# A change to a kernel

A Trainium2 kernel in Tile for eight cores. Each change is traced through the code before it is run; then its result is given, and at the end why.

## The inputs

From the reference program:

~~~python
D_MODEL = 2048
BATCH = 1
SEQ = 512
DEPTH = 1
CTX_LEN = 256
GRID_W = 64
EPS = 1e-6
MIX_W = D_MODEL
HY_W = D_MODEL // 4
MLA_HEADS = 8
MLA_DN = 128
MLA_DR = 64
MLA_DV = 128
MLA_W = MLA_HEADS * MLA_DV
Q_RANK = D_MODEL // 4
KV_RANK = D_MODEL // 8
POOL_W = D_MODEL // 4
POOL_WINDOWS = (2, 4, 8, 16)
N_POOL_GROUPS = len(POOL_WINDOWS)
POOL_GROUP = POOL_W // N_POOL_GROUPS
SHORT_CONV = 3
FILTER_EMB = 33
FILTER_BANDS = (FILTER_EMB - 1) // 2
FILTER_HIDDEN = 64
DECAY_TARGET = 1e-2
FAST_DECAY = 0.3
SLOW_DECAY = 1.5
ROPE_BASE = 10000.0
Q_BLOCK = 128
ATTN_SCALE = (MLA_DN + MLA_DR) ** -0.5
OFF_HY = 0
OFF_HY_G = OFF_HY + 3 * HY_W
OFF_Q = OFF_HY_G + HY_W
OFF_KV = OFF_Q + Q_RANK
OFF_KR = OFF_KV + KV_RANK
OFF_MLA_G = OFF_KR + MLA_DR
OFF_POOL = OFF_MLA_G + MLA_W
OFF_POOL_G = OFF_POOL + POOL_W
N_IN = OFF_POOL_G + POOL_W
kernel_name = "hybrid_hyena_mla_pool_prefix_dit"
~~~

The reference program's inputs, by name, type and shape, before any split over the cores:

~~~text
x: bfloat16 [1, 512, 2048]
c: bfloat16 [1, 2048]
ctx: bfloat16 [1, 256, 2048]
c_ctx: bfloat16 [2048]
norm_g: bfloat16 [1, 2048]
w_ada: bfloat16 [1, 2048, 6144]
b_ada: bfloat16 [1, 6144]
w_in: bfloat16 [1, 2048, 4928]
hy_conv_w: bfloat16 [1, 3, 1536]
hy_conv_b: bfloat16 [1, 1536]
hf_w1: bfloat16 [1, 33, 64]
hf_b1: bfloat16 [1, 64]
hf_freq: bfloat16 [1, 64]
hf_w2: bfloat16 [1, 64, 64]
hf_b2: bfloat16 [1, 64]
hf_w3: bfloat16 [1, 64, 2048]
hy_bias: bfloat16 [1, 2, 512]
q_norm_g: bfloat16 [1, 512]
w_uq: bfloat16 [1, 512, 1536]
kv_norm_g: bfloat16 [1, 256]
w_ukv: bfloat16 [1, 256, 2048]
w_pool: bfloat16 [1, 4, 128, 128]
pool_scale: bfloat16 [1, 512]
w_out: bfloat16 [1, 2048, 2048]
final_norm_g: bfloat16 [2048]
~~~

## The kernel

This version passes the check below. Parts that the changes do not touch are left out, as marked.

~~~python
import math
import numpy as np
import ml_dtypes
from concourse import mybir
import concourse.bass as bass
from concourse.masks import make_identity
BF = mybir.dt.bfloat16
F32 = mybir.dt.float32
F32R = mybir.dt.float32r
ALU = mybir.AluOpType
ACT = mybir.ActivationFunctionType
AX = mybir.AxisListType
# ... lines 13 to 32 left out
def _consts():
# ... lines 34 to 38 left out
    dft = np.stack([tiles(np.cos(ang)), tiles(np.sin(ang))], axis=1).astype(bf)
    phi = np.pi * (n + 0.5) / 1024
    ph = np.stack([np.cos(phi), np.sin(phi), -np.sin(phi)], 0).reshape(3, 4, 128).transpose(2, 0, 1)
    ph = np.ascontiguousarray(ph).astype(np.float32)
# ... lines 43 to 67 left out
    krt = np.zeros((8, 96, 64), np.float32)
    krt[:, 64:, :32] = 1.0
    for r in range(8):
        krt[r, :64, :32] = c[64 * r:64 * r + 64]
        krt[r, :64, 32:] = s[64 * r:64 * r + 64]
    sel = np.zeros((4, 96), np.float32)
    sel[0:2, 0:64] = 1.0
    sel[2:4, 64:96] = 1.0
    return dict(dft=dft, ph=ph, feats=feats, decay=decay, band=band, cs_q=cs_q, krt=krt, sel=sel)
class Mem:
# ... lines 78 to 82 left out
    def tile(self, shape, dt, name):
        n = mybir.dt.size(dt)
        for d in shape[1:]:
            n *= d
        n = -(-n // self.UNIT)
        best, off = None, 0
        while off + n <= self.LIMIT:
            late, hit = 0, None
            for u in range(off, off + n):
                f = self.freed[u]
                if f is None:
                    hit = u
                    break
                late = max(late, f)
            if hit is not None:
                off = hit + 1
                continue
            if best is None or late < best[0]:
                best = (late, off)
                if late == 0:
                    break
            off += 1 if n < 64 else 16
        assert best, (name, n * self.UNIT)
        off = best[1]
        self.freed[off:off + n] = [None] * n
        t = self.pool.tile(shape, dt, name=name, offset=off * self.UNIT)
        self.at[id(t)] = (off, n, t)
        return t
    def free(self, *tiles):
        self.clock += 1
        for t in tiles:
            off, n, _ = self.at.pop(id(t))
            self.freed[off:off + n] = [self.clock] * n
def kernel(tc, ins, outs):
    nc = tc.nc
    K = {k: nc.inline_tensor(v, name=f"cst_{k}") for k, v in _consts().items()}
    with nc.allow_non_contiguous_dma(reason="column slices"), \
            tc.sbuf_pool(name="sb", bufs=1) as sbp, tc.sbuf_pool(name="wk", bufs=2) as wk, \
            tc.psum_pool(name="pp", bufs=4) as pp, tc.psum_pool(name="ps2", bufs=2) as pp2:
        sb = Mem(sbp)
# ... lines 123 to 125 left out
        qall = sb.tile([128, 4, 512], F32R, name="qall")
# ... lines 127 to 129 left out
        shared = [modall[:], xall[:], kvall[:], qall[:], hpall[:]] + [m[:] for m in mlall] + [o[:] for o in oall]
        with tc.collective(replica_groups=G, shared_outs=shared, sems=14) as cc:
            with tc.manual_schedule():
                _body(tc, nc, ins, outs, K, cc, sb, wk, pp, pp2, modall, xall, kvall, qall, hpall, mlall, oall)
def _body(tc, nc, ins, outs, K, cc, sb, wk, pp, pp2, modall, xall, kvall, qall, hpall, mlall, oall):
    V, S, P, T = nc.vector, nc.scalar, nc.gpsimd, nc.tensor
# ... lines 136 to 138 left out
    pida = nc.scalar.partition_id()
    pidp = nc.gpsimd.partition_id()
    def h2v(ap):
        return ap.rearrange("p (h t) -> p h t", h=2)
    def ps(shape, dt=F32, name="ps"):
        return pp.tile(shape, dt, name=name, tag="ps")
# ... lines 145 to 149 left out
    def token(i):
        return P.memset(tok[0:1, i:i + 1], 0.0)
    W = ins["w_in"]
    wsrc = ins["w_ada"][0]
    LO, HI, ALLP = slice(0, 64), slice(64, 128), slice(0, 128)
    p64 = bass.ds(pid * 64, 64)
    bulk = []
    def pace(d, *after):
        for a in after:
            tc.add_manual_dep(d.ins, a.ins.name, SYNC, reason="paced load")
        return d
    def big(out, src, *after):
        d = nc.sync.dma_start(out=out, in_=src)
        bulk.append(d)
        pace(d, *bulk[-1 - DEPTH:-DEPTH], *after)
        return d
    def small(eng, shape, src, name, dt=BF):
        t = sb.tile(shape, dt, name=name)
        eng.dma_start(out=t[:], in_=src)
        return t
    def wcols(t, o, off, n, *after):
        big(t[:, :, o:o + n], W[0, :, bass.ds(pid * n + off, n)].rearrange("(k p) c -> p k c", p=128), *after)
    def whalf(t, off, h, *after):
        big(t[:, 8 * h:8 * h + 8], W[0, 1024 * h:1024 * h + 1024, off].rearrange("(k p) c -> p k c", p=128), *after)
    idb = sb.tile([128, 128], BF, name="idb")
    make_identity(nc, idb[:])
    onef = sb.tile([128, 128], F32, name="onef")
    V.memset(onef[:], 1.0)
    oneb = sb.tile([128, 128], BF, name="oneb")
    V.memset(oneb[:], 1.0)
    nhalf = sb.tile([128, 4], F32, name="nhalf")
    V.memset(nhalf[:], -0.5)
    idf = sb.tile([128, 128], F32, name="idf")
    V.tensor_copy(out=idf[:], in_=idb[:])
    def rsqrt(out, in_, scale, n):
# ... lines 185 to 187 left out
        V.tensor_scalar(out=tv, in0=in_, scalar1=scale, scalar2=EPS, op0=ALU.mult, op1=ALU.add)
        P.tensor_tensor(out=out, in0=tv, in1=nhalf[0:p, 0:n], op=ALU.pow)
# ... lines 190 to 192 left out
    def wload(t, o, off, n, h, *after):
        big(t[:, 8 * h:8 * h + 8, o:o + n], W[0, 1024 * h:1024 * h + 1024, bass.ds(pid * n + off, n)].rearrange("(k p) c -> p k c", p=128), *after)
    cvec = sb.tile([128, 2, 16], BF, name="cvec")
    S.dma_start(out=cvec[:, 0], in_=ins["c"][0].rearrange("(p k) -> p k", k=16))
    S.dma_start(out=cvec[:, 1], in_=ins["c_ctx"][:].rearrange("(p k) -> p k", k=16))
    own = sb.tile([96, 2048], BF, name="own")
    nc.sync.dma_start(out=own[0:64], in_=ins["x"][0, p64, :])
    wada = sb.tile([128, 16, 512], BF, name="wada")
    wads = []
    for part in range(2):
        for h in range(2):
            wad = nc.sync.dma_start(out=wada[:, 8 * h:8 * h + 8, 256 * part:256 * part + 256],
                              in_=wsrc[:, bass.ds(pid * 256 + 2048 * part, 256)].rearrange("(p k) n -> p k n", k=16)[:, 8 * h:8 * h + 8])
            wads.append(wad)
    nc.sync.dma_start(out=own[64:96], in_=ins["ctx"][0])
    wkv = sb.tile([128, 16, 320], BF, name="wkv")
    kvl = []
    for h in range(2):
        kvl.append(nc.sync.dma_start(out=wkv[:, 8 * h:8 * h + 8], in_=W[0, 1024 * h:1024 * h + 1024, 2560:2880].rearrange("(k p) c -> p k c", p=128)))
    hfw1 = small(S, [33, 64], ins["hf_w1"][0], "hfw1")
    hfw2 = small(S, [64, 64], ins["hf_w2"][0], "hfw2")
    feats = small(S, [33, 512], K["feats"][:, :], "feats", F32)
# ... lines 215 to 229 stand in the diff
    cb = ins["hy_conv_b"].rearrange("k (g c) -> k g c", c=512)
    P.dma_start(out=prmB[0:3].rearrange("k (g c) -> k g c", g=2), in_=cw[:, 0:2, bass.ds(pidp * 64, 64)])
    P.dma_start(out=prmB[3:4].rearrange("k (g c) -> k g c", g=2), in_=cb[:, 0:2, bass.ds(pidp * 64, 64)])
    P.dma_start(out=prmB[4:7, 64:128], in_=cw[:, 2, bass.ds(pidp * 64, 64)])
    P.dma_start(out=prmB[7:8, 64:128], in_=cb[:, 2, bass.ds(pidp * 64, 64)])
    P.dma_start(out=prmB[4:5, 0:64], in_=ins["pool_scale"][:, :])
    junk = sb.tile([96, 2048], BF, name="junk")
    ss_o = sb.tile([96, 1], F32, name="ss_o")
    r_o = sb.tile([96, 1], F32, name="r_o")
    ownT = sb.tile([128, 16, 64], BF, name="ownT")
    for h in range(2):
        po = ps([128, 8, 64], BF, name="po")
        for k in range(8):
            T.transpose(po[:, k], own[0:64, 128 * (8 * h + k):128 * (8 * h + k) + 128], idb[0:64, 0:64])
        V.tensor_copy(out=ownT[:, 8 * h:8 * h + 8], in_=po[:])
    ce = sb.tile([128, 2, 16], F32, name="ce")
    S.activation(out=ce[:], in_=cvec[:], func=ACT.Silu)
    S.activation(out=junk[0:64], in_=own[0:64], func=ACT.Square, accum_out=ss_o[0:64])
    cs4 = sb.tile([128, 2, 2, 16], BF, name="cs4")
    V.tensor_copy(out=cs4[:, 0], in_=ce[:])
    V.tensor_tensor(out=cs4[:, 1], in0=ce[:], in1=cs4[:, 0], op=ALU.subtract)
    w1f = sb.tile([33, 64], F32, name="w1f")
    w2f = sb.tile([64, 64], F32, name="w2f")
    V.tensor_copy(out=w1f[:], in_=hfw1[:])
    V.tensor_copy(out=w2f[:], in_=hfw2[:])
    fp = sb.tile([64, 3], F32, name="fp")
    V.tensor_copy(out=fp[:], in_=prmF[:])
# ... lines 257 to 267 stand in the diff
        V.tensor_scalar(out=a[:], in0=pin, scalar1=fp[:, bcol:bcol + 1], scalar2=fr[:, 0:1], op0=ALU.add, op1=ALU.mult)
        V.tensor_scalar(out=b[:], in0=a[:], scalar1=MAGIC, scalar2=MAGIC, op0=ALU.add, op1=ALU.subtract)
        V.tensor_tensor(out=a[:], in0=a[:], in1=b[:], op=ALU.subtract)
        S.activation(out=out, in_=a[:], func=ACT.Sin, scale=2 * math.pi)
    h1 = sb.tile([64, 512], F32, name="h1")
    h2 = sb.tile([64, 512], BF, name="h2")
    p1 = ps([64, 512], name="p1")
# ... lines 275 to 288 stand in the diff
            T.matmul(modp[:, ct], lhsT=wada[:, kk, 128 * ct:128 * ct + 128], rhs=cs4[:, :, :, kk].rearrange("p a b -> p (a b)"),
                     start=kk == 0, stop=kk == 15)
    m1 = sb.tile([128, 4, 4], F32, name="m1")
    V.tensor_copy(out=m1[:], in_=modp[:])
    m2 = sb.tile([128, 4, 2], F32, name="m2")
    V.tensor_tensor(out=m2[:], in0=m1[:, :, 0:2], in1=m1[:, :, 2:4], op=ALU.add)
    V.tensor_tensor(out=m2[:], in0=m2[:], in1=prA[:, 0:4].unsqueeze(2).to_broadcast([128, 4, 2]), op=ALU.add)
    mv = msg[:, 0:8].rearrange("p (j f) -> p j f", j=2)
    V.scalar_tensor_tensor(out=mv[:, :, 0:2], in0=m2[:, 2:4], scalar=1.0, in1=prA[:, 4:6].unsqueeze(2).to_broadcast([128, 2, 2]),
                           op0=ALU.add, op1=ALU.mult)
# ... lines 299 to 304 stand in the diff
    decay = small(P, [128, 4, 64], K["decay"][bass.ds(pidp, 1)].rearrange("a p j c -> (a p) j c"), "decay", F32)
    S.activation(out=junk[64:96], in_=own[64:96], func=ACT.Square, accum_out=ss_o[64:96])
    ctxT = sb.tile([128, 16, 32], BF, name="ctxT")
    poc = ps([128, 16, 32], BF, name="poc")
# ... lines 309 to 315 stand in the diff
    for h in range(2):
        wload(wA, 0, 0, 64, h, [sent, xsent][h])
        wload(wA, 64, 512, 64, h)
    wC = sb.tile([128, 16, 128], BF, name="wC")
    for h in range(2):
        wload(wC, 0, 2048, 64, h)
    for h in range(2):
        wload(wC, 64, 1536, 64, h)
    wukv = sb.tile([128, 2, 256], BF, name="wukv")
    big(wukv[:], ins["w_ukv"][0].rearrange("(k p) c -> p k c", p=128))
    wuq = sb.tile([128, 4, 192], BF, name="wuq")
    big(wuq[:], ins["w_uq"][0].rearrange("(p j) c -> p j c", j=4))
    dft = sb.tile([128, 2, 4, 512], BF, name="dft")
    for i in range(2):
        big(dft[:, i], K["dft"][:, i])
    wB = sb.tile([128, 16, 128], BF, name="wB")
    wcols(wB, 0, 4416, 64)
# ... lines 333 to 346 stand in the diff
    hk = sb.tile([128, 16, 96], F32, name="hk")
    hh = sb.tile([128, 16, 100], BF, name="hh")
    hl = sb.tile([128, 16, 100], BF, name="hl")
    shv = mod[:, :, 2:4]
    hh4 = hh[:, :, 96:100].rearrange("p k (a b) -> p k a b", b=2)
    V.memset(hl[:, :, 96:100], 0.0)
    pkv = ps([100, 320], name="pkv")
    def kv_scale(q):
        kq = slice(4 * q, 4 * q + 4)
        V.tensor_tensor(out=hk[:, kq, 0:64], in0=ownT[:, kq], in1=mod[:, kq, 0:1].to_broadcast([128, 4, 64]), op=ALU.mult)
        V.tensor_tensor(out=hk[:, kq, 64:96], in0=ctxT[:, kq], in1=mod[:, kq, 1:2].to_broadcast([128, 4, 32]), op=ALU.mult)
        S.copy(out=hh[:, kq, 0:96], in_=hk[:, kq])
    def kv_low(q):
        kq = slice(4 * q, 4 * q + 4)
        V.tensor_tensor(out=hl[:, kq, 0:96], in0=hk[:, kq], in1=hh[:, kq, 0:96], op=ALU.subtract)
    def kv_mm(q):
        for w, first, last in ((hh, q == 0, False), (hl, False, q == 3)):
            for k in range(4 * q, 4 * q + 4):
                T.matmul(pkv[:], lhsT=w[:, k], rhs=wkv[:, k], start=first and k == 0, stop=last and k == 15)
    kv_scale(0)
    V.tensor_copy(out=hh4[:, :, :, 0], in_=shv)
    V.tensor_tensor(out=hh4[:, :, :, 1], in0=shv, in1=hh4[:, :, :, 0], op=ALU.subtract)
    for q in range(4):
        if q < 3:
            kv_scale(q + 1)
        kv_low(q)
    S.copy(out=rbc[:].rearrange("p (r t) -> p r t", r=8), in_=modall[:, :, 8:72])
# ... lines 374 to 380 stand in the diff
    shw = sb.tile([100, 320], F32R, name="shw")
    ub = sb.tile([96, 320], F32, name="ub")
    ukv = sb.tile([96, 320], F32, name="ukv")
    ss_k = sb.tile([96, 1], F32, name="ss_k")
    r_k = sb.tile([96, 1], F32, name="r_k")
    kvr = sb.tile([96, 384], F32, name="kvr")
    kc = sb.tile([96, 2, 32], F32, name="kc")
    kss = sb.tile([96, 2, 32], F32, name="kss")
    skv = sb.tile([128, 3, 96], F32R, name="skv")
    pkb = ps([96, 320], name="pkb")
# ... lines 391 to 397 stand in the diff
            hi = xall[:, :, k, :].rearrange("p (h r) t -> p h r t", h=2)
            if eng is S:
                S.mul(out=ho, in_=hi, mul=mod[:, k, 0:1])
# ... lines 401 to 407 stand in the diff
    modulate(V, 5, 6)
    modulate(S, 7)
    modulate(V, 8, 9)
    modulate(S, 10)
    modulate(V, 11, 12)
    modulate(S, 13)
    modulate(V, 14, 15)
    bs = sb.tile([128, 4], F32, name="bs")
    def cols(w, mids={}):
        pc = pp2.tile([128, 2, 512], F32, name="pc", tag="sc")
        for k in range(16):
            if k in mids:
                mids[k]()
            T.matmul(pc[:, 0, 0:258], lhsT=w[:, k], rhs=hT[:, k, 0, 0:258], start=k == 0, stop=k == 15)
            T.matmul(pc[:, 1, 0:256], lhsT=w[:, k], rhs=hT[:, k, 1, 0:256], start=k == 0, stop=k == 15)
        return pc
    def bsum(i, pc):
        V.tensor_reduce(out=bs[:, i:i + 1], in_=pc[:, 0, 256:258], axis=AX.X, op=ALU.add)
    def silu_gate(pc, p, i, name, dt, tanh=False):
        t = sb.tile([128, 512], F32, name=name + "_u")
        V.tensor_tensor(out=h2v(t[p]), in0=pc[p, :, 0:256], in1=rb2[p], op=ALU.mult)
        g = sb.tile([128, 512], dt, name=name)
        if tanh:
            V.tensor_scalar(out=t[p], in0=t[p], scalar1=bs[p, i:i + 1], scalar2=0.5, op0=ALU.add, op1=ALU.mult)
            th = sb.tile([128, 512], F32, name=name + "_t")
            S.activation(out=th[p], in_=t[p], func=ACT.Tanh)
            V.scalar_tensor_tensor(out=g[p], in0=th[p], scalar=1.0, in1=t[p], op0=ALU.add, op1=ALU.mult)
            sb.free(th)
        else:
            S.activation(out=g[p], in_=t[p], func=ACT.Silu, bias=bs[p, i:i + 1])
        sb.free(t)
        return g
    def conv_in(pc, i, p, c0, out):
        up_ = sb.tile([128, 514], F32, name=f"upad{i}")
        V.memset(up_[p, 0:1], 0.0)
        V.memset(up_[p, 513:514], 0.0)
        V.tensor_tensor(out=h2v(up_[p, 1:513]), in0=pc[p, :, 0:256], in1=rb2[p], op=ALU.mult)
        V.tensor_scalar(out=up_[p, 1:513], in0=up_[p, 1:513], scalar1=bs[p, i:i + 1], scalar2=None, op0=ALU.add)
        S.activation(out=out[p], in_=up_[p, 0:512], func=ACT.Identity, scale=prB[p, c0:c0 + 1], bias=prB[p, c0 + 3:c0 + 4])
        return up_
    def conv_tap(up_, j, p, c0, out):
        V.scalar_tensor_tensor(out=out[p], in0=up_[p, j:j + 512], scalar=prB[p, c0 + j:c0 + j + 1], in1=out[p], op0=ALU.mult, op1=ALU.add)
    kf = sb.tile([128, 4, 2, 2, 64], F32, name="kf")
    sqk = sb.tile([128, 4, 2, 2, 64], BF, name="sqk")
    ab = sb.tile([128, 4, 2, 2, 64], BF, name="ab")
    p3s = []
    def mid_a():
        for h in range(2):
            p3 = ps([128, 2, 256], name="p3")
# ... lines 457 to 463 stand in the diff
    V.tensor_tensor(out=kc[:], in0=kin, in1=krt[:, 0:32].unsqueeze(1).to_broadcast([96, 2, 32]), op=ALU.mult)
    V.tensor_tensor(out=kss[:], in0=kin, in1=krt[:, 32:64].unsqueeze(1).to_broadcast([96, 2, 32]), op=ALU.mult)
    V.tensor_tensor(out=kvr[:, 256:288], in0=kc[:, 0], in1=kss[:, 1], op=ALU.subtract)
    V.tensor_tensor(out=kvr[:, 288:320], in0=kc[:, 1], in1=kss[:, 0], op=ALU.add)
    sb.free(hk, hl, ctxT, wkv, h1, ownT)
    wq32 = sb.tile([128, 16, 64], F32, name="wq32")
    wqp = sb.tile([128, 16, 128], BF, name="wqp")
    P.tensor_tensor(out=wq32[:], in0=wC[:, :, 0:64], in1=mod[:, :, 0:1].to_broadcast([128, 16, 64]), op=ALU.mult)
    rsqrt(r_k[:], ss_k[:], 1.0 / 256, 1)
    V.tensor_copy(out=kvr[:, 320:384], in_=kvr[:, 256:320])
    def taps(h):
        js = slice(2 * h, 2 * h + 2)
        for j in range(2):
            V.tensor_tensor(out=kf[:, 2 * h + j].rearrange("p o d c -> p (o d) c"), in0=p3s[h][:, j].rearrange("p (e c) -> p e c", c=64),
                            in1=decay[:, 2 * h + j:2 * h + j + 1].to_broadcast([128, 4, 64]), op=ALU.mult)
        if h == 0:
            V.memset(kf[0:1, 0, :, 1], 0.0)
    taps(0)
    taps(1)
    V.tensor_scalar(out=kvr[:, 0:256], in0=ukv[:, 0:256], scalar1=r_k[:, 0:1], scalar2=None, op0=ALU.mult)
    pkt = ps([128, 3, 96], name="pkt")
    pn1 = ps([128, 1], name="pn1")
    def mid_c1():
        for i in range(3):
            T.transpose(pkt[:, i], kvr[:, 128 * i:128 * i + 128], idf[0:96, 0:96])
        S.copy(out=skv[:], in_=pkt[:])
        gather(kvall[:], skv[:], s_kv, "R p j f -> S p R j f")
    def mid_c2():
        for i in range(8):
# ... lines 493 to 510 stand in the diff
        P.tensor_tensor(out=ab[:, js, 1], in0=kf[:, js, :, 0], in1=kf[:, js, :, 1], op=ALU.subtract)
    rn1 = sb.tile([128, 1], F32, name="rn1")
    rsqrt(rn1[:], pn1[:], 1.0, 1)
    dgn = sb.tile([128, 128], F32, name="dgn")
    V.tensor_scalar(out=dgn[:], in0=idf[:], scalar1=rn1[:, 0:1], scalar2=2.0 / 1024, op0=ALU.mult, op1=ALU.mult)
    fold = sb.tile([128, 64], F32R, name="fold")
    V.tensor_tensor(out=fold[:], in0=idf[:, 0:64], in1=idf[:, 64:128], op=ALU.add)
    sb.free(shw, ub, ukv, kvr, junk, hh, wq32, upA)
    wadag = sb.tile([128, 16, 256], BF, name="wadag")
    wuf = sb.tile([128, 4, 256], F32R, name="wuf")
    wpair = wuq[:, :, 128:192].rearrange("p j (i e) -> p j e i", e=2)
    gf = sb.tile([128, 2, 4], F32, name="gf")
    def gfb(i, *shape):
        g = gf[:, i].unsqueeze(2)
        for _ in shape[1:]:
            g = g.unsqueeze(3)
        return g.to_broadcast([128, 4] + list(shape))
    P.tensor_copy(out=gf[:, 0], in_=qng[:])
    P.tensor_scalar(out=gf[:, 1], in0=qng[:], scalar1=-1.0, scalar2=None, op0=ALU.mult)
    P.tensor_tensor(out=wuf[:, :, 0:128], in0=wuq[:, :, 0:128], in1=gfb(0, 128), op=ALU.mult)
    bsum(0, pcC)
    sgh = silu_gate(pcC, HI, 0, "sgh", BF)
    kvg = prB[:, 8:10]
    wkf = sb.tile([128, 2, 128], F32R, name="wkf")
    wvb = sb.tile([128, 2, 128], BF, name="wvb")
    for k in range(2):
        S.mul(out=wkf[:, k], in_=wukv[:, k, 0:128], mul=kvg[:, k:k + 1])
        S.mul(out=wvb[:, k], in_=wukv[:, k, 128:256], mul=kvg[:, k:k + 1])
    warm = sb.tile([128, 4], F32, name="warm")
    S.activation(out=warm[:], in_=nhalf[:], func=ACT.Exp)
    pq = ps([128, 512], name="pq")
    for k in range(16):
        T.matmul(pq[:], lhsT=wqp[:, k], rhs=xall[:, :, k, :], start=k == 0, stop=k == 15)
    sb.free(xall)
    pvx = ps([128, 4, 128], BF, name="pvx")
    for t in range(4):
        T.transpose(pvx[:, t], cvA[:, 128 * t:128 * t + 128], idb[:])
    pn = ps([128, 256], name="pn")
    T.matmul(pn[:, 128:256], lhsT=oneb[0:1], rhs=rows[:, 0:128], start=True, stop=True)
    T.matmul(pn[:, 0:128], lhsT=onef[:], rhs=dgn[:], start=True, stop=True)
    uq = sb.tile([128, 512], F32R, name="uq")
    V.tensor_tensor(out=uq[:], in0=pq[:], in1=rbc[:], op=ALU.mult)
    vx = sb.tile([128, 4, 128], BF, name="vx")
    V.tensor_copy(out=vx[:], in_=pvx[:])
    rn = sb.tile([128, 128], F32, name="rn")
    S.copy(out=rn[:], in_=pn[:, 0:128])
    hyb = sb.tile([128, 128], F32, name="hyb")
    S.mul(out=hyb[:], in_=pn[:, 128:256], mul=2.0 / 1024)
    HcHs = sb.tile([128, 2, 4, 128], F32, name="HcHs")
    ph2s = []
    def spec_mm(f):
        ph2 = ps([128, 4, 128], name="ph2")
        for cs in range(2):
            for j in range(4):
                T.matmul(ph2[:, 2 * cs:2 * cs + 2], lhsT=dft[:, cs, j, 128 * f:128 * f + 128], rhs=ab[:, j].rearrange("p a o c -> p (a o c)"),
                         start=j == 0, stop=j == 3)
        ph2s.append(ph2)
    def spec(f):
        ph2 = ph2s[f]
        tm = wk.tile([128, 2, 128], F32, name="tm")
        S.mul(out=tm[:, 0], in_=ph2[:, 0], mul=ph[:, 0, f:f + 1])
        S.mul(out=tm[:, 1], in_=ph2[:, 3], mul=ph[:, 0, f:f + 1])
        V.scalar_tensor_tensor(out=tm[:, 0], in0=ph2[:, 2], scalar=ph[:, 1, f:f + 1], in1=tm[:, 0], op0=ALU.mult, op1=ALU.add)
        V.scalar_tensor_tensor(out=tm[:, 1], in0=ph2[:, 1], scalar=ph[:, 2, f:f + 1], in1=tm[:, 1], op0=ALU.mult, op1=ALU.add)
# ... lines 575 to 583 stand in the diff
    qsent = token(2)
    ckb = sb.tile([128, 8, 2, 96], BF, name="ckb")
    P.tensor_copy(out=ckb[:], in_=kvall[:, :, 0:2, :].bitcast(F32))
    P.tensor_tensor(out=wuf[:, :, 128:192].rearrange("p j (e i) -> p j e i", e=2), in0=wpair, in1=gfb(0, 2, 32), op=ALU.mult)
    P.tensor_tensor(out=wuf[:, :, 192:224], in0=wpair[:, :, 1], in1=gfb(1, 32), op=ALU.mult)
    P.tensor_tensor(out=wuf[:, :, 224:256], in0=wpair[:, :, 0], in1=gfb(0, 32), op=ALU.mult)
    sb.free(wqp, uq, wC, cvA, wA, h2, kf, sqk, w3, decay)
    wo = sb.tile([128, 16, 256], BF, name="wo")
    for h in range(2):
        big(wadag[:, 8 * h:8 * h + 8],
            wsrc[:, bass.ds(pid * 256 + 4096, 256)].rearrange("(p k) n -> p k n", k=16)[:, 8 * h:8 * h + 8], qsent)
    wpr = sb.tile([128, 16, 128], BF, name="wpr")
    for h in range(2):
        whalf(wpr, bass.ds((pid // 2) * 128 + 3904, 128), h)
    wD = sb.tile([128, 16, 128], BF, name="wD")
    for h in range(2):
        whalf(wD, bass.ds(pid * 128 + 2880, 128), h)
    big(wo[0:64, 0:8], ins["w_out"][0, 1536:2048].rearrange("(k p) n -> p k n", p=64))
    big(wo[64:128, 0:8], ins["w_out"][0, 0:512].rearrange("(k p) n -> p k n", p=64))
    big(wo[:, 8:12], ins["w_out"][0, 512:1024].rearrange("(k p) n -> p k n", p=128))
    big(wo[:, 12:16], ins["w_out"][0, 1024:1536].rearrange("(k p) n -> p k n", p=128))
    band = sb.tile([128, 576], BF, name="band")
    big(band[:], K["band"][bass.ds(pid // 2, 1)].rearrange("a p c -> (a p) c"))
    wpl = sb.tile([128, 64], BF, name="wpl")
    nc.sync.dma_start(out=wpl[:], in_=ins["w_pool"][0, 0, :, bass.ds((pid % 2) * 64, 64)])
    xres = sb.tile([128, 4, 256], BF, name="xres")
    big(xres[:], ins["x"][0, :, bass.ds(pid * 256, 256)].rearrange("(t p) n -> p t n", p=128))
    spec_mm(1)
    spec(0)
    spec_mm(2)
    spec(1)
    Ys = [sb.tile([128, 2, 4, 128], BF, name=f"Y{o}") for o in range(2)]
    P.memset(Ys[1][:, :, :, 0:64], 0.0)
    spec_mm(3)
    spec(2)
    def forward(rhs_of):
        pf = ps([128, 2, 4, 64], name="pf")
        for cs in range(2):
            for f in range(4):
                for j in range(4):
                    T.matmul(pf[:, cs, f], lhsT=dft[:, cs, j, 128 * f:128 * f + 128], rhs=rhs_of(j), start=j == 0, stop=j == 3)
        return pf
    def product(pf, o):
        t1 = wk.tile([128, 2, 4, 64], F32, name="t1", bufs=1)
        t2 = wk.tile([128, 2, 4, 64], F32, name="t2", bufs=1)
        Y = Ys[o][:, :, :, 64:128]
        for cs in range(2):
            V.tensor_tensor(out=t1[:, cs], in0=pf[:, cs], in1=HcHs[:, 0, :, 64 * o:64 * o + 64], op=ALU.mult)
            V.tensor_tensor(out=t2[:, cs], in0=pf[:, cs], in1=HcHs[:, 1, :, 64 * o:64 * o + 64], op=ALU.mult)
        V.tensor_tensor(out=Y[:, 0], in0=t1[:, 0], in1=t2[:, 1], op=ALU.subtract)
        V.tensor_tensor(out=Y[:, 1], in0=t1[:, 1], in1=t2[:, 0], op=ALU.add)
        return Y
    pf1 = forward(lambda j: vx[:, j, 0:64])
    spec(3)
    sb.free(ab)
    knT = sb.tile([128, 768], F32R, name="knT")
    for h in range(2):
        pk = ps([128, 384], name="pk")
        for k in range(2):
            T.matmul(pk[:], lhsT=wkf[:, k], rhs=kvall[:, 4 * h:4 * h + 4, k, :], start=k == 0, stop=k == 1)
# ... lines 644 to 650 stand in the diff
        for i in range(4):
            for k in range(2):
                T.matmul(pv[:, i], lhsT=ckb[:, 4 * h + i, k], rhs=wvb[:, k], start=k == 0, stop=k == 1)
        S.copy(out=vv[:, 4 * h:4 * h + 4], in_=pv[:])
    sb.free(ckb, wvb, wukv)
    QT = sb.tile([128, 512], F32R, name="QT")
    QR = sb.tile([128, 512], F32R, name="QR")
    for i in range(2):
        pQ = ps([128, 512], name="pQ")
        for j in range(4):
            T.matmul(pQ[:], lhsT=wuf[:, j, 128 * i:128 * i + 128], rhs=qall[:, j], start=j == 0, stop=j == 3)
        if i == 0:
            S.copy(out=QT[:], in_=pQ[:])
        else:
            V.tensor_tensor(out=QR[:], in0=pQ[:], in1=csq[:], op=ALU.mult)
    prq = ps([128, 4], name="prq")
    for t in range(4):
        for j in range(4):
            T.matmul(prq[:, t:t + 1], lhsT=sqq[:, j, 128 * t:128 * t + 128], rhs=oneb[:, 0:1], start=j == 0, stop=j == 3)
    rq = sb.tile([128, 4], F32, name="rq")
    rsqrt(rq[:], prq[:], 1.0 / 512, 4)
    V.tensor_scalar(out=rq[:], in0=rq[:], scalar1=SCALE, scalar2=None, op0=ALU.mult)
    sb.free(wuq, wuf, sqq, csq)
    pz = ps([128, 4, 64], name="pz")
    for t in range(4):
        for i in range(8):
            T.matmul(pz[:, t], lhsT=dft[:, i // 4, i % 4, 128 * t:128 * t + 128], rhs=Y1[:, i // 4, i % 4], start=i == 0, stop=i == 7)
# ... lines 678 to 689 left out
        V.tensor_reduce(out=mx[:], in_=sc[:, :, 0:384], axis=AX.XY, op=ALU.max)
        nb = wk.tile([128, 1], F32, name="nb")
        V.scalar_tensor_tensor(out=nb[:], in0=mx[:], scalar=-1.0, in1=rq[:, t:t + 1], op0=ALU.mult, op1=ALU.mult)
        Pm = wk.tile([128, 768], BF, name="Pm")
        sm = wk.tile([128, 1], F32, name="sm")
        S.activation(out=Pm[:].rearrange("p (h n) -> p h n", h=2), in_=sc[:, :, 0:384], func=ACT.Exp, scale=rq[:, t:t + 1], bias=nb[:, 0:1], accum_out=sm[:])
# ... lines 696 to 699 left out
        V.reciprocal(out=rs[:], in_=d["sm"][:])
        Pn = wk.tile([128, 768], BF, name="Pn")
        V.tensor_scalar(out=Pn[:], in0=d["Pm"][:], scalar1=rs[:, 0:1], scalar2=None, op0=ALU.mult)
        d["Pn"] = Pn
    def turn_p(t, pT=None):
        pT = pT or ps([96, 8, 128], BF, name="pT")
        for r in range(8):
            T.transpose(pT[:, r], st[t]["Pn"][:, 96 * r:96 * r + 96], idb[:])
        st[t]["pT"] = pT
    def take_p(t):
        pT = st[t]["pT"]
        PT = wk.tile([96, 8, 128], BF, name="PT", bufs=4)
        V.tensor_copy(out=PT[:, 0:4], in_=pT[:, 0:4])
        S.copy(out=PT[:, 4:8], in_=pT[:, 4:8])
        st[t]["PT"] = PT
    def values(t):
        pa = ps([128, 128], name="pa")
        for r in range(8):
            T.matmul(pa[:], lhsT=vv[:, r], rhs=st[t]["PT"][:, r], start=r == 0, stop=r == 7)
        ml = wk.tile([128, 128], BF, name="ml", bufs=4)
        V.tensor_tensor(out=ml[:], in0=pa[:], in1=sgm[:, 128 * t:128 * t + 128], op=ALU.mult)
        gather(mlall[t][:], ml[:], s_ml[t], "R p f -> S p R f")
    scores(0)
    soft(0)
    V.tensor_tensor(out=z[:], in0=pz[:], in1=vx[:, :, 64:128], op=ALU.mult)
    norm_p(0)
    def mid_b():
        turn_p(0)
        scores(1)
    pcB = cols(wB, {12: mid_b})
    take_p(0)
    soft(1)
    bsum(2, pcB)
    cvB = sb.tile([128, 512], BF, name="cvB")
    upB = sb.tile([128, 514], F32, name="upB")
    ug = sb.tile([64, 512], F32, name="ug")
    tg = sb.tile([64, 512], F32, name="tg")
    sgp = sb.tile([64, 512], BF, name="sgp")
    V.tensor_tensor(out=h2v(upB[HI, 1:513]), in0=pcB[HI, :, 0:256], in1=rb2[HI], op=ALU.mult)
    V.tensor_tensor(out=h2v(ug[:]), in0=pcB[LO, :, 0:256], in1=rb2[LO], op=ALU.mult)
    V.memset(upB[HI, 0:1], 0.0)
    V.memset(upB[HI, 513:514], 0.0)
    V.tensor_scalar(out=upB[HI, 1:513], in0=upB[HI, 1:513], scalar1=bs[HI, 2:3], scalar2=None, op0=ALU.add)
    S.activation(out=cvB[HI], in_=upB[HI, 0:512], func=ACT.Identity, scale=prB[HI, 4:5], bias=prB[HI, 7:8])
    V.tensor_scalar(out=ug[:], in0=ug[:], scalar1=bs[LO, 2:3], scalar2=0.5, op0=ALU.add, op1=ALU.mult)
    S.activation(out=tg[:], in_=ug[:], func=ACT.Tanh)
    norm_p(1)
# ... lines 747 to 761 stand in the diff
    conv_tap(upB, 1, HI, 4, cvB)
# ... lines 763 to 769 stand in the diff
    gx2 = sb.tile([128, 512], F32, name="gx2")
    P.tensor_tensor(out=gx2[HI], in0=sgh[HI], in1=cvB[HI], op=ALU.mult)
    V.scalar_tensor_tensor(out=sgp[:], in0=tg[:], scalar=1.0, in1=ug[:], op0=ALU.add, op1=ALU.mult)
    for r in (8, 12, 0, 4):
        fold_gate(r, r + 4)
    norm_p(2)
# ... lines 776 to 790 stand in the diff
    sgm = sb.tile([128, 512], F32, name="sgm")
    def gate_mm(h, ks):
        n = 258 - 2 * h
        for k in ks:
            T.matmul(pcD[h][:, 0:n], lhsT=wD[:, k], rhs=hT[:, k, h, 0:n], start=k == 0, stop=k == 15)
    def gate(h):
        if h == 0:
            V.tensor_reduce(out=bs[:, 3:4], in_=pcD[0][:, 256:258], axis=AX.X, op=ALU.add)
        t = wk.tile([128, 256], F32, name="gu")
        V.tensor_tensor(out=t[:], in0=pcD[h][:, 0:256], in1=rbc[:, 256 * h:256 * h + 256], op=ALU.mult)
        V.tensor_scalar(out=t[:], in0=t[:], scalar1=bs[:, 3:4], scalar2=0.5, op0=ALU.add, op1=ALU.mult)
        th = wk.tile([128, 256], F32, name="gt_")
        S.activation(out=th[:], in_=t[:], func=ACT.Tanh)
        V.scalar_tensor_tensor(out=sgm[:, 256 * h:256 * h + 256], in0=th[:], scalar=1.0, in1=t[:], op0=ALU.add, op1=ALU.mult)
# ... lines 805 to 814 stand in the diff
        T.matmul(pd[:, lo:hi], lhsT=up[:, j], rhs=band[:, o:o + hi - lo], start=j == 0, stop=j == 3, skip_group_check=True)
    S.copy(out=dT[:], in_=pd[:])
# ... lines 817 to 845 stand in the diff
        pout.append(px)
        T.matmul(px, lhsT=idb[:], rhs=xres[:, t], start=True, stop=False, skip_group_check=True)
        for r in range(8):
            T.matmul(px, lhsT=hpall[:, r, 128 * t:128 * t + 128], rhs=wo[:, r], start=False, stop=False, skip_group_check=True)
    def out_mla(t):
        px = pout[t]
        for r in range(8):
            T.matmul(px, lhsT=mlall[t][:, r], rhs=wo[:, 8 + r], start=False, stop=r == 7, skip_group_check=True)
        om = wk.tile([128, 257], BF, name="om", bufs=4)
        sx = wk.tile([128, 1], F32, name="sx")
        jk = wk.tile([128, 256], BF, name="jk")
        S.activation(out=jk[:], in_=px, func=ACT.Square, accum_out=sx[:])
        V.tensor_tensor(out=om[:, 0:256], in0=px, in1=fg[:], op=ALU.mult)
        V.tensor_copy(out=om[:, 256:257], in_=sx[:])
        gather(oall[t][:], om[:], s_o[t], "R p f -> S p R f")
    def norm(t):
        so = wk.tile([128, 1], F32, name="so")
        V.tensor_reduce(out=so[:], in_=oall[t][:, :, 256:257], axis=AX.XY, op=ALU.add)
        sq = wk.tile([128, 1], F32, name="sq")
        S.activation(out=sq[:], in_=so[:], func=ACT.Sqrt, scale=1.0 / 2048, bias=epsb[:, 0:1])
        ro = wk.tile([128, 1], F32, name="ro", bufs=4)
        V.reciprocal(out=ro[:], in_=sq[:])
        st[t]["ro"] = ro
    def store(t):
        for h in range(1 + t // 3):
            rr = slice(0, 8) if t < 3 else slice(4 * h, 4 * h + 4)
            fo = oall[t][:, rr, 0:256]
            V.tensor_scalar(out=fo, in0=fo, scalar1=st[t]["ro"][:, 0:1], scalar2=None, op0=ALU.mult)
            dst = outs[0][0, 128 * t:128 * t + 128, :].rearrange("p (r n) -> p r n", r=8)[:, rr]
# ... lines 875 to 881 stand in the diff
    norm(0)
    store(0)
    out_mla(2)
    out_hp(3)
    norm(1)
    store(1)
    out_mla(3)
    for t in range(2, 4):
        norm(t)
        store(t)
~~~

## The check

Each version is built for the chip and then run in the instruction-level simulator with its race detector on. The run must end, and the outputs must be finite and agree with the reference within bounds. A version can fail by a data race, a semaphore race, a deadlock, NaN or inf, wrong values, a read of memory that it has not written, or a refusal by the build. The simulator fills memory that was never written with NaN and refuses most reads of bytes that still belong to an earlier tile. Tile gives a tile its slot at its first write; tiles of one tag take their slots in the order in which the code first writes them, while other ready work may be reordered; a deadlock over slots is found when the kernel is built.

## Change 1, to the kernel above

~~~diff
--- before.py
+++ after.py
@@ -215,15 +215,15 @@
     prmF = sb.tile([64, 3], BF, name="prmF")
     for i, n in enumerate(("hf_b1", "hf_freq", "hf_b2")):
         P.dma_start(out=prmF[:, i:i + 1], in_=ins[n][0].unsqueeze(1))
-    prmA = sb.tile([6, 128], BF, name="prmA")
+    prmA = sb.tile([8, 128], BF, name="prmA")
     S.dma_start(out=prmA[4:6], in_=ins["norm_g"][0].rearrange("(j p) -> j p", j=2))
-    for i in range(2):
-        S.dma_start(out=prmA[2 * i:2 * i + 2], in_=ins["b_ada"][0, bass.ds(pida * 256 + 2048 * i, 256)].rearrange("(j p) -> j p", j=2))
+    for i in range(3):
+        o = (0, 2, 6)[i]
+        S.dma_start(out=prmA[o:o + 2], in_=ins["b_ada"][0, bass.ds(pida * 256 + 2048 * i, 256)].rearrange("(j p) -> j p", j=2))
     prmB = sb.tile([10, 128], BF, name="prmB")
     V.memset(prmB[:], 0.0)
     rows = sb.tile([1, 640], BF, name="rows")
     P.dma_start(out=rows[:, 0:128].rearrange("a (o c) -> a o c", o=2), in_=ins["hy_bias"][:, :, :])
-    P.dma_start(out=rows[:, 128:384], in_=ins["b_ada"][:, bass.ds(pidp * 256 + 4096, 256)])
     P.dma_start(out=rows[:, 384:640], in_=ins["final_norm_g"][:].unsqueeze(0))
     P.dma_start(out=prmB[8:10], in_=ins["kv_norm_g"][0].rearrange("(j p) -> j p", j=2))
     cw = ins["hy_conv_w"][0].rearrange("k (g c) -> k g c", c=512)
@@ -257,11 +257,6 @@
     fr = sb.tile([64, 1], F32, name="fr")
     V.tensor_scalar(out=fr[:], in0=fp[:, 1:2], scalar1=1.0 / (2 * math.pi), scalar2=None, op0=ALU.mult)
     rsqrt(r_o[0:64], ss_o[0:64], 1.0 / 2048, 1)
-    krt = small(P, [96, 64], K["krt"][bass.ds(pidp, 1)].rearrange("a p c -> (a p) c"), "krt", F32)
-    self_ = sb.tile([100, 96], F32, name="self")
-    P.dma_start(out=self_[96:100], in_=K["sel"][:, :])
-    qng = small(P, [128, 4], ins["q_norm_g"][0].rearrange("(p j) -> p j", j=4), "qng")
-    ph = small(P, [128, 3, 4], K["ph"][:, :, :], "ph", F32)
     def sine(pin, bcol, out):
         a = wk.tile([64, 512], F32, name="sin_a", bufs=1)
         b = wk.tile([64, 512], F32, name="sin_b", bufs=1)
@@ -275,14 +270,15 @@
     T.matmul(p1[:], lhsT=w1f[:], rhs=feats[:], start=True, stop=True)
     dgo = sb.tile([64, 64], F32, name="dgo")
     V.tensor_scalar(out=dgo[:], in0=idf[0:64, 0:64], scalar1=r_o[0:64, 0:1], scalar2=None, op0=ALU.mult)
-    pA = ps([128, 6], BF, name="pA")
-    T.transpose(pA[:], prmA[:], idb[0:6, 0:6])
+    pA = ps([128, 8], BF, name="pA")
+    T.transpose(pA[:], prmA[:], idb[0:8, 0:8])
     pro = ps([128, 64], name="pro")
     T.matmul(pro[:], lhsT=onef[0:64], rhs=dgo[:], start=True, stop=True)
-    prA = sb.tile([128, 6], F32, name="prA")
+    prA = sb.tile([128, 8], F32, name="prA")
     V.tensor_copy(out=prA[:], in_=pA[:])
     msg = sb.tile([128, 72], F32, name="msg")
     V.tensor_copy(out=msg[:, 8:72], in_=pro[:])
+    sine(p1[:], 0, h1[:])
     modp = ps([128, 4, 4], name="modp")
     for ct in range(4):
         for kk in range(16):
@@ -299,6 +295,11 @@
     V.tensor_copy(out=mv[:, :, 2:4], in_=m2[:, 0:2])
     gather(modall[:], msg[:], s_mod, "R p f -> S p R f")
     sent = token(0)
+    krt = small(P, [96, 64], K["krt"][bass.ds(pidp, 1)].rearrange("a p c -> (a p) c"), "krt", F32)
+    self_ = sb.tile([100, 96], F32, name="self")
+    P.dma_start(out=self_[96:100], in_=K["sel"][:, :])
+    qng = small(P, [128, 4], ins["q_norm_g"][0].rearrange("(p j) -> p j", j=4), "qng")
+    ph = small(P, [128, 3, 4], K["ph"][:, :, :], "ph", F32)
     pace(gather(xall[:], ownT[:], s_x, "R p k f -> S p R k f"), kvl[0])
     xsent = token(3)
     w3 = small(P, [64, 4, 64], ins["hf_w3"][0].rearrange("h (e c) -> h e c", c=512)[:, :, bass.ds(pidp * 64, 64)], "w3")
@@ -309,7 +310,6 @@
     for k in range(16):
         T.transpose(poc[:, k], own[64:96, 128 * k:128 * k + 128], idb[64:96, 64:96])
     V.tensor_copy(out=ctxT[:], in_=poc[:])
-    sine(p1[:], 0, h1[:])
     rsqrt(r_o[64:96], ss_o[64:96], 1.0 / 2048, 1)
     sb.free(own)
     wA = sb.tile([128, 16, 128], BF, name="wA")
@@ -333,14 +333,14 @@
     wcols(wB, 64, 1024, 64)
     csq = sb.tile([128, 512], F32, name="csq")
     big(csq[:], K["cs_q"][:, :])
-    screp = sb.tile([128, 16, 128], BF, name="screp")
-    P.tensor_copy(out=screp[:], in_=cs4[:, 0, 0].unsqueeze(2).to_broadcast([128, 16, 128]))
+    p2 = ps([64, 512], name="p2")
     pw = ps([128, 512], name="pw")
     for i in range(NWARM):
+        if i == 3:
+            T.matmul(p2[:], lhsT=w2f[:], rhs=h1[:], start=True, stop=True)
         T.matmul(pw[:], lhsT=oneb[:], rhs=wada[:, i], start=True, stop=True)
+    sine(p2[:], 2, h2[:])
     sb.free(wada, ce, feats)
-    p2 = ps([64, 512], name="p2")
-    T.matmul(p2[:], lhsT=w2f[:], rhs=h1[:], start=True, stop=True)
     V.tensor_copy(out=mod[:].rearrange("p (r j) f -> p r (j f)", j=2), in_=modall[:, :, 0:8])
     rbc = sb.tile([128, 512], F32, name="rbc")
     hT = sb.tile([128, 16, 2, 258], BF, name="hT")
@@ -374,7 +374,6 @@
     rb2 = h2v(rbc[:])
     kv_mm(0)
     kv_mm(1)
-    sine(p2[:], 2, h2[:])
     kv_mm(2)
     kv_mm(3)
     V.tensor_copy(out=hT[:, :, 0, 256:258], in_=hh4[:, :, 0, :])
@@ -391,7 +390,6 @@
     sel = sb.tile([100, 96], F32R, name="sel")
     P.tensor_copy(out=sel[96:100], in_=self_[96:100])
     S.copy(out=shw[96:100], in_=pkv[96:100])
-    T.matmul(pkb[:], lhsT=sel[96:100], rhs=shw[96:100], start=True, stop=True, tile_position=(96, 0))
     def modulate(eng, *ks):
         for k in ks:
             ho = hT[:, k, :, 0:256].rearrange("p h (r t) -> p h r t", t=64)
@@ -401,7 +399,6 @@
             else:
                 V.tensor_scalar(out=ho, in0=hi, scalar1=mod[:, k, 0:1], scalar2=None, op0=ALU.mult)
     modulate(S, 1)
-    S.copy(out=ub[:], in_=pkb[:])
     modulate(V, 0)
     modulate(V, 2, 3)
     modulate(S, 4)
@@ -457,7 +454,10 @@
             for j in range(2):
                 T.matmul(p3[:, j], lhsT=h2[:, 128 * (2 * h + j):128 * (2 * h + j) + 128], rhs=w3[:].rearrange("p e c -> p (e c)"), start=True, stop=True)
             p3s.append(p3)
-    pcA = cols(wA, {8: mid_a})
+    def mid_a0():
+        T.matmul(pkb[:], lhsT=sel[96:100], rhs=shw[96:100], start=True, stop=True, tile_position=(96, 0))
+    pcA = cols(wA, {3: mid_a0, 8: mid_a})
+    S.copy(out=ub[:], in_=pkb[:])
     V.scalar_tensor_tensor(out=ukv[:], in0=pkv[0:96], scalar=r_o[:, 0:1], in1=ub[:], op0=ALU.mult, op1=ALU.add)
     S.activation(out=junk[0:96, 0:256], in_=ukv[:, 0:256], func=ACT.Square, accum_out=ss_k[:])
     kin = ukv[:, 256:320].rearrange("p (i e) -> p e i", e=2)
@@ -493,18 +493,18 @@
             T.matmul(pn1[:], lhsT=sqk[:, i // 2, i % 2].rearrange("p o c -> p (o c)"), rhs=oneb[:, 0:1], start=i == 0, stop=i == 7)
     pB = ps([128, 10], BF, name="pB")
     T.transpose(pB[:], prmB[:], idb[0:10, 0:10])
+    S.copy(out=wqp[:, :, 0:64], in_=wq32[:])
+    pcC = cols(wC, {3: mid_c1, 12: mid_c2})
     prB = sb.tile([128, 10], F32, name="prB")
     V.tensor_copy(out=prB[:], in_=pB[:])
     bsum(1, pcA)
     cvA = sb.tile([128, 512], BF, name="cvA")
-    S.copy(out=wqp[:, :, 0:64], in_=wq32[:])
     upA = conv_in(pcA, 1, ALLP, 0, cvA)
     for j in range(4):
         S.activation(out=sqk[:, j].rearrange("p d o c -> p o d c"), in_=kf[:, j], func=ACT.Square)
     V.tensor_tensor(out=wqp[:, :, 64:128], in0=wq32[:], in1=wqp[:, :, 0:64], op=ALU.subtract)
     conv_tap(upA, 1, ALLP, 0, cvA)
     conv_tap(upA, 2, ALLP, 0, cvA)
-    pcC = cols(wC, {3: mid_c1, 12: mid_c2})
     for h in range(2):
         js = slice(2 * h, 2 * h + 2)
         P.tensor_tensor(out=ab[:, js, 0], in0=kf[:, js, :, 0], in1=kf[:, js, :, 1], op=ALU.add)
@@ -575,9 +575,9 @@
         E = P if f < 2 else V
         V.tensor_tensor(out=HcHs[:, :, f], in0=tm[:], in1=rn[:].unsqueeze(1).to_broadcast([128, 2, 128]), op=ALU.mult)
         E.tensor_tensor(out=HcHs[:, 0, f], in0=HcHs[:, 0, f], in1=hyb[:], op=ALU.add)
-    spec_mm(0)
     pqs = ps([64, 512], name="pqs")
     T.matmul(pqs[:], lhsT=fold[:], rhs=uq[:], start=True, stop=True)
+    spec_mm(0)
     uqT = sb.tile([64, 512], F32R, name="uqT")
     V.tensor_scalar(out=uqT[:], in0=pqs[:], scalar1=bs[0:64, 0:1], scalar2=None, op0=ALU.add)
     gather(qall[:], uqT[:], s_q, "R (q j) f -> S (R q) j f", sizes={"j": 4})
@@ -644,7 +644,8 @@
         S.copy(out=knT[:, 384 * h:384 * h + 384], in_=pk[:])
     Y1 = product(pf1, 0)
     sqq = sb.tile([128, 4, 512], BF, name="sqq")
-    S.activation(out=sqq[:], in_=qall[:].bitcast(F32), func=ACT.Square)
+    S.activation(out=sqq[:, 0:2], in_=qall[:, 0:2].bitcast(F32), func=ACT.Square)
+    P.tensor_tensor(out=sqq[:, 2:4], in0=qall[:, 2:4].bitcast(F32), in1=qall[:, 2:4].bitcast(F32), op=ALU.mult)
     vv = sb.tile([96, 8, 128], BF, name="vv")
     for h in range(2):
         pv = ps([96, 4, 128], name="pv")
@@ -747,15 +748,23 @@
     pf2 = forward(lambda j: z[:, j])
     gt = sb.tile([128, 256], F32, name="gt")
     fg = sb.tile([128, 256], F32, name="fg")
-    pg = ps([128, 256], name="pg")
-    for kk in range(16):
-        T.matmul(pg[:], lhsT=screp[:, kk], rhs=wadag[:, kk], start=kk == 0, stop=False)
-    T.matmul(pg[:], lhsT=oneb[0:1], rhs=rows[:, 128:384], start=False, stop=True)
-    S.copy(out=gt[:], in_=pg[:])
+    pgc = ps([128, 2], name="pgc")
+    for ct in range(2):
+        for kk in range(16):
+            T.matmul(pgc[:, ct:ct + 1], lhsT=wadag[:, kk, 128 * ct:128 * ct + 128], rhs=cs4[:, 0, 0, kk:kk + 1], start=kk == 0, stop=kk == 15)
+    gc = sb.tile([128, 2], F32, name="gc")
+    V.tensor_tensor(out=gc[:], in0=pgc[:], in1=prA[:, 6:8], op=ALU.add)
+    dgg = sb.tile([128, 2, 128], F32, name="dgg")
+    for ct in range(2):
+        V.tensor_scalar(out=dgg[:, ct], in0=idf[:], scalar1=gc[:, ct:ct + 1], scalar2=None, op0=ALU.mult)
     pfg = ps([128, 256], name="pfg")
     T.matmul(pfg[:], lhsT=oneb[0:1], rhs=rows[:, 384:640], start=True, stop=True)
     S.copy(out=fg[:], in_=pfg[:])
-    sb.free(screp, wadag, cs4)
+    sb.free(wadag, cs4)
+    def spread_gate():
+        pg = ps([128, 256], name="pg")
+        T.matmul(pg[:], lhsT=onef[:], rhs=dgg[:].rearrange("p a b -> p (a b)"), start=True, stop=True)
+        S.copy(out=gt[:], in_=pg[:])
     def fold_gate(r0, r1):
         P.tensor_tensor(out=wo[:, r0:r1], in0=wo[:, r0:r1], in1=gt[:].unsqueeze(1).to_broadcast([128, r1 - r0, 256]), op=ALU.mult)
     product(pf2, 1)
@@ -763,7 +772,15 @@
     def mid_p():
         turn_p(1)
         scores(2)
-    pcp = cols(wpr, {2: mid_p})
+        spread_gate()
+    hp = sb.tile([128, 512], BF, name="hp")
+    pys = []
+    def mid_py():
+        py = ps([128, 512], name="py")
+        for i in range(8):
+            T.matmul(py[:], lhsT=Ys[1][:, i // 4, i % 4], rhs=dft[:, i // 4, i % 4], start=i == 0, stop=i == 7)
+        pys.append(py)
+    pcp = cols(wpr, {2: mid_p, 11: mid_py})
     take_p(1)
     soft(2)
     conv_tap(upB, 2, HI, 4, cvB)
@@ -776,15 +793,7 @@
     upT = sb.tile([128, 512], BF, name="upT")
     V.tensor_tensor(out=h2v(upT[:]), in0=pcp[:, :, 0:256], in1=rb2, op=ALU.mult)
     sb.free(wB, upB, ug, tg)
-    hp = sb.tile([128, 512], BF, name="hp")
-    py = ps([128, 512], name="py")
-    for i in range(8):
-        T.matmul(py[:], lhsT=Ys[1][:, i // 4, i % 4], rhs=dft[:, i // 4, i % 4], start=i == 0, stop=i == 7)
     put = ps([128, 4, 128], BF, name="put")
-    pT2 = ps([96, 8, 128], BF, name="pT")
-    pd = ps([128, 512], name="pd")
-    pT3 = ps([96, 8, 128], BF, name="pT")
-    ppl = ps([64, 512], name="ppl")
     up = sb.tile([128, 4, 128], BF, name="up")
     dT = sb.tile([128, 512], BF, name="dT")
     pcD = [pp2.tile([128, 2, 512], F32, name="pcD", tag="sc")[:, 0]]
@@ -805,10 +814,11 @@
     for t in range(4):
         T.transpose(put[:, t], upT[:, 128 * t:128 * t + 128], idb[:])
     S.copy(out=up[:], in_=put[:])
-    V.tensor_tensor(out=hp[HI], in0=py[HI], in1=gx2[HI], op=ALU.mult)
-    turn_p(2, pT2)
+    V.tensor_tensor(out=hp[HI], in0=pys[0][HI], in1=gx2[HI], op=ALU.mult)
+    turn_p(2)
     scores(3)
     gate_mm(0, range(0, 1))
+    pd = ps([128, 512], name="pd")
     for j in range(4):
         lo, hi = max(128 * j - 8, 0), min(128 * j + 136, 512)
         o = 144 * j + lo - (128 * j - 8)
@@ -817,29 +827,27 @@
     take_p(2)
     gate_mm(0, range(1, 8))
     soft(3)
+    ppl = ps([64, 512], name="ppl")
     T.matmul(ppl[:], lhsT=wpl[:], rhs=dT[:], start=True, stop=True)
     V.scalar_tensor_tensor(out=hp[LO], in0=ppl[:], scalar=prB[LO, 4:5], in1=sgp[:], op0=ALU.mult, op1=ALU.mult)
     for h in range(2):
         gather(hpall[:, :, 256 * h:256 * h + 256], hp[:, 256 * h:256 * h + 256], s_hp[h], "R p f -> S p R f")
     gate_mm(0, range(8, 16))
+    gate(0)
     norm_p(3)
     pcD.append(ps([128, 512], name="pcD1"))
     gate_mm(1, range(0, 8))
-    gate(0)
-    turn_p(3, pT3)
+    values(0)
+    values(1)
     gate_mm(1, range(8, 12))
-    values(0)
+    turn_p(3)
     take_p(3)
     gate_mm(1, range(12, 16))
-    values(1)
     gate(1)
-    values(2)
-    values(3)
-    sb.free(wpr, upT)
-    sb.free(wD, hT)
+    sb.free(wpr, upT, wD, hT)
     pout = []
     def out_hp(t):
-        if t < 2:
+        if t >= 2:
             px = ps([128, 256], name="pout")[:]
         else:
             px = pp2.tile([128, 2, 512], F32, name="pout", tag="sc")[:, 0, 0:256]
@@ -875,7 +883,9 @@
             (nc.sync if h == 0 else S).dma_start(out=dst, in_=fo)
     S.activation(out=warm[:], in_=onef[:, 0:4], func=ACT.Sqrt)
     out_hp(0)
+    values(2)
     out_mla(0)
+    values(3)
     out_hp(1)
     out_mla(1)
     out_hp(2)
~~~

### Trace

1. The hunks in order.
 - prmA grows to [8,128] and takes a third b_ada slice. The rows[:,128:384] load goes.
 - The krt, self_, qng and ph loads move after `sent`.
 - pA and prA grow to 8 columns. `sine(p1...)` moves ahead of modp.
 - screp goes. p2 is written inside the warm loop, and `sine(p2...)` follows the loop.
 - The pkb matmul moves into mid_a0 at k=3 of cols(wA). The ub copy moves after pcA.
 - `pcC = cols(wC, {3: mid_c1, 12: mid_c2})` moves up, ahead of prB, bsum(1), conv_in and the sqk squares.
 - pqs goes before spec_mm(0). The sqq square is split between S and P.
 - The gate becomes pgc, gc, dgg and spread_gate. py moves into mid_py.
 - put stays, pT2, pd, pT3, ppl, gate and values are reordered, and pout swaps pools.

2. prmA: rows 0:2, 2:4 and 6:8 come from b_ada with i = 0, 1, 2 (offsets 0, 2048, 4096); 4:6 come from norm_g. All 8 rows are written. The transpose uses idb[0:8,0:8] and gives [128,8] BF. prA[:,0:4] and [:,4:6] keep their meaning, and 6:8 hold the gate bias for this core's 256 columns. Complete.

3. Moved loads: is krt, self_, qng or ph read before its new place? krt is first read in `kc`, self_ in the `sel` copy, qng in `gf`, and ph in spec. All four come later.

4. p1, p2 and the sines: p1 is written before `sine(p1[:], 0, h1[:])`, and h1 before the i==3 matmul. w2f was written earlier. h2 is written before mid_a reads it. feats is freed after p1's matmul, which is its reader. Is w2f still alive? It is never freed.

5. PSUM tag "ps" has 4 slots. First writes run po, po, p1, pA, pro, modp, poc, p2, pw, pkv, pkb, p3, p3, pB, pkt, pn1. poc takes pA's slot, read by the prA copy. p2 and pw take those of pro and p1, whose sine reads now come earlier, pkb takes poc's, and the p3 tiles take those of p2 and pw. All their readers are already issued. pB takes pkb's slot, read by the ub copy, which stands before the pB transpose. pkt takes pkv's slot; the last reader there is the ukv op. pn1 takes the first p3's slot, read by taps(0). There is no cycle here.

6. pkb in mid_a0: shw[96:100] is written by `S.copy(out=shw[96:100], in_=pkv[96:100])` and sel[96:100] by P, both above cols(wA). The ub copy stands after pcA and before ukv reads ub. In order.

7. pcC moved up: everything its callbacks read must now be written above the call or inside it at an earlier point.
 - mid_c1 (k=3) transposes kvr[:, 0:384]. Columns 256:320 come from the kc/kss ops, 320:384 from the copy, and 0:256 from `V.tensor_scalar(out=kvr[:, 0:256] ...)`. All stand above.
 - mid_c2 (k=12) issues 8 matmuls: `T.matmul(pn1[:], lhsT=sqk[:, i // 2, i % 2].rearrange(...), rhs=oneb[:, 0:1], start=i == 0, stop=i == 7)`. For i=0 it reads sqk[:,0,0], for i=4 sqk[:,2,0], and for i=7 sqk[:,3,1].
 - Who writes sqk? The only printed writer is `S.activation(out=sqk[:, j]..., in_=kf[:, j], func=ACT.Square)` for j in range(4).

8. Where does that writer stand now? In the old text it came before `pcC = cols(wC, ...)`. In the new text the order is pB transpose, wqp copy, `pcC = cols(...)`, prB copy, bsum(1), conv_in, and only then the sqk loop. cols calls `mids[k]()` while it runs, so at k=12 the eight pn1 matmuls are emitted before any instruction has written sqk.

9. Can tracking rescue the order? Dependencies follow the order in which instructions are written. The later Square is a write after a read, so it would wait for the matmuls, not the reverse. No cycle forms: S waits on T, and T waits for nothing from these squares. pn1 therefore reads 8 × [128,128] bf16 that this tile never received. sqk's bytes are either fresh memory, filled with NaN, or bytes left by an earlier freed tile, whose read is refused. Does taps write sqk? It writes only kf. mid_a writes only p3.

10. The consequence: pn1 feeds `rsqrt(rn1[:], pn1[:], 1.0, 1)`, then dgn, rn and HcHs, so the Hyena filter norm is affected on every core. The read itself is the first thing to go wrong.

11. Could a slot deadlock at build come earlier? Later "ps" order: pq takes the second p3's slot (taps(1) done), pvx takes pB's (prB copy), pn takes pkt's (skv copy), pqs takes pn1's (rsqrt). The ph2 tiles take the slots of pq, pvx, pn and pqs, and the readers uq, vx, rn/hyb and uqT all stand earlier. pT0, pf2, pgc and pfg replace pQ0, pQ1, prq and pz. pT1 takes pT0's slot after take_p(0), and pg and py take those of pgc and pfg. put, pT2, pd, ppl, pcD1, pa0, pa1, pT3, pa2, pa3 and the two pout tiles are then first written in that order. Each earlier reader is issued first on the printed lines. The bodies of scores and part of soft are left out.

12. "sc" tag, two slots: pcp takes pcB's slot, scores(2) takes sc1's after soft(1), pcD0 takes pcp's after upT, and scores(3) takes sc2's after soft(2). pout0 and pout1 follow gate(0) and soft(3). No cycle.

13. Values: values(0) and values(1) read sgm[:,0:256], written by gate(0) above them. values(2) and values(3) follow gate(1). These close.

14. The gate: gc = pgc + prA[:,6:8] has one PSUM input. onef transposed against the two diagonals spreads gc over rows, giving the same 256 columns as before. dgg and onef are both F32. spread_gate runs at k=2 of cols(wpr), before fold_gate reads gt. The P square of sqq[:,2:4] uses SBUF operands only, as GpSimd requires, since the Trainium skill's PSUM page bars that engine from PSUM.

15. Weighing: the build has no printed cycle or illegal operand. The sqk read stands ahead of its only writer on every schedule, because it is fixed by program order. The forecast is a read of memory not yet written (or still holding an earlier tile's bytes) at mid_c2. NaN downstream would be the second face of the same fault.

Verdict before the run: it reads memory that it has not written, or goes out of bounds (chance of passing: 3 in 100).

### Result

The version read memory that it had not written, or went out of bounds.

~~~text
concourse.bass_interp.WorkerFailure: Worker process crashed during simulation: 1 (exit code 1), 2 (exit code 1), 3 (exit code 1), 4 (exit code 1), 5 (exit code 1), 6 (exit code 1), 7 (exit code 1), 8 (exit code 1)
Worker 1 raised RuntimeError: Attempt to read data for sbuf tensor sqk_491 (id: 92) accessed memory that's potentially conflicting with
- wada_152 (line 108, id: 29)
(The other workers' errors are in this exception's `raised`, and on stderr.)
~~~

## Trying a fix

Steps 7 to 9 found it. `sqk_491` (id: 92) is the tile that `mid_c2` reads; its bytes still belong to the freed `wada_152` (id: 29), the earlier-tile case of step 9. The four squares must be issued before `cols(wC, ...)`; `kf` is already complete there.

~~~diff
--- before.py
+++ after.py
@@ -495,4 +495,6 @@
     T.transpose(pB[:], prmB[:], idb[0:10, 0:10])
     S.copy(out=wqp[:, :, 0:64], in_=wq32[:])
+    for j in range(4):
+        S.activation(out=sqk[:, j].rearrange("p d o c -> p o d c"), in_=kf[:, j], func=ACT.Square)
     pcC = cols(wC, {3: mid_c1, 12: mid_c2})
     prB = sb.tile([128, 10], F32, name="prB")
@@ -501,6 +503,4 @@
     cvA = sb.tile([128, 512], BF, name="cvA")
     upA = conv_in(pcA, 1, ALLP, 0, cvA)
-    for j in range(4):
-        S.activation(out=sqk[:, j].rearrange("p d o c -> p o d c"), in_=kf[:, j], func=ACT.Square)
     V.tensor_tensor(out=wqp[:, :, 64:128], in0=wq32[:], in1=wqp[:, :, 0:64], op=ALU.subtract)
     conv_tap(upA, 1, ALLP, 0, cvA)
~~~

The squares now take over the bytes of `wada` after its readers and precede all eight `pn1` matmuls. They need only `kf`, finished by `taps(0)` and `taps(1)`, so no wait turns back on `cols(wC)`. The early `pcC` stays, and no tile or space is added. The slot orders of both PSUM tags close on a recount. What remains is a fault hidden behind this one, in the reordered tail or in left-out lines. Chance of passing: 86 in 100.

The patched version passed the check.

The run confirms that the four squares above `cols(wC, ...)` close the fault; it was not run on a chip. This cures it. Given up: `S.copy(out=skv[:], in_=pkt[:])` again stands behind the squares on `S`, so they no longer follow the early `cols`. "must be issued before `cols(wC, ...)`" is too strict: only `mid_c2` reads `sqk`, so the squares could stand in `mid_c1` after that copy. The forecast's slot recount guessed at `scores`, left out.

## Why change 1 failed

Tile takes dependencies from the order in which instructions are written, so a writer placed after a reader can only wait for it. Most reads of bytes still belonging to an earlier tile are refused; that rule is the checker's. Before the change the squares stood above `pcC = cols(wC, {3: mid_c1, 12: mid_c2})`.

On a chip (not run) the code gives `pn1` a norm summed from leftover bytes, and through `rn1` and `dgn` it scales the filter spectrum wrongly.

The trace in hindsight. The forecast was right, by the right cause, found in steps 7 to 9. Step 9 left open fresh NaN or an earlier tile's bytes; the message settles the second.

Step 3 holds: the `sel` copy is the first printed reader of `self_`, and `kc` is the first printed reader of `krt`.

Step 5 is false in writing `p2` before `pw`: `pw` is first written at i=0 of the warm loop and `p2` only at i=3, so `pw` takes the slot of `pro` and `p2` that of `p1`. Step 12 is false in putting `pcD0` before `scores(3)`: `gate_mm(0, range(0, 1))`, the first write of `pcD0`, stands after `scores(3)`. With `scores` on that tag, as the step takes it, `scores(3)` still follows the tile of `scores(2)`, `pcD0` follows `pcp`, and the two `pout` tiles follow `soft(3)` and `gate(0)`. In both places the earlier readers still stand above, so no cycle arises and the verdict is untouched.

Steps 11 and 12 rested partly on the left-out bodies of `scores` and `soft`. The failing run reached simulation, so its build had found no deadlock over slots; the patched version keeps the same slot orders and passed. Step 15's NaN downstream was not reached.

To carry over. When a call that runs callbacks, such as `cols(w, mids)`, is moved up, list every buffer each callback reads and check that its writer is still issued before that read, above the call or inside it at an earlier point.
